# Transformer block: gated linear attention, gated delta net, gated merge, MLP

A Trainium2 kernel in Tile, and a series of changes to it. Each change is traced through the code, then its result is given.

The kernel splits each fp32 operand of its dense products into a high and a low F32R part, and `dense_b` accumulates three products per contraction step in a two-bank PSUM tile from `pmt()`. Work beside the dense products is queued with `at` on an agenda, and each of the eight `tick()` calls in `dense_b` traces the entries that are due. Each `gdn_head` runs three dense products (`psq`, `psv`, `psg`), while the recurrent chain `c0`, `c1`, `c2` of the head before is traced during its 24 ticks. Large SBUF tiles come mostly from tagged slots (30 of `w4`, 8 of `wt`, 4 of `hd`, 2 of `sl`), and small PSUM results from four `pa` banks. Tile adds the semaphores; outside the strict stretches an engine's ready work may be reordered.

## The inputs

The reference program's inputs, by name, type and shape:

~~~text
x: float32 [1, 1024, 1024]
c: float32 [1, 1024]
ada_w: float32 [1, 1024, 6144]
ada_b: float32 [1, 6144]
pre_mix_w: float32 [1, 1024]
post_mix_w: float32 [1, 1024]
pre_mlp_w: float32 [1, 1024]
post_mlp_w: float32 [1, 1024]
w_in: float32 [1, 1024, 9248]
gla_w_lr: float32 [1, 16, 512]
gla_b_lr: float32 [1, 512]
gla_onorm_w: float32 [1, 256]
gdn_conv_w: float32 [1, 4, 3072]
gdn_a_log: float32 [1, 8]
gdn_dt_bias: float32 [1, 8]
gdn_onorm_w: float32 [1, 128]
w_branch_gla: float32 [1, 1024, 1024]
w_branch_gdn: float32 [1, 1024, 1024]
w_out: float32 [1, 1024, 1024]
mlp_w1: float32 [1, 1024, 4096]
mlp_w2: float32 [1, 4096, 1024]
~~~

## The kernel

This version passes the check below. Parts that the changes do not touch are left out, as marked.

~~~python
from contextlib import ExitStack, nullcontext
import concourse.bass as bass
import concourse.tile as tile
from concourse import mybir
from concourse.masks import make_identity
from concourse._compat import with_exitstack
F32 = mybir.dt.float32
F32R = mybir.dt.float32r
I32 = mybir.dt.int32
U32 = mybir.dt.uint32
AF = mybir.ActivationFunctionType
ALU = mybir.AluOpType
PSUM = bass.MemoryType.PSUM
DRAM = bass.MemoryType.DRAM
D = 1024
S = 1024
NT = 8
EPS = 1e-6
C_AQ, C_AK, C_AV, C_AG, C_LR = 0, 512, 1024, 2048, 3072
C_DQ, C_DK, C_DV, C_DG, C_BETA, C_DA, C_MA, C_MD = 3088, 4112, 5136, 6160, 7184, 7192, 7200, 8224
N4, NWT, NHD, NSL = 30, 8, 4, 2
class InOrder:
    def __init__(self, tc, engine):
        self.tc, self.engine, self.strict, self.last, self.recent = tc, engine, False, None, None
# ... lines 25 to 34 left out
    def behind(self):
        return self.tc.issue_after(self.recent)
@with_exitstack
def block_kernel(ctx: ExitStack, tc: tile.TileContext, x, c, ada_w, ada_b, pre_mix_w, post_mix_w,
# ... lines 39 to 44 left out
    cp = ctx.enter_context(tc.tile_pool(name="cp", bufs=1))
    sm = ctx.enter_context(tc.tile_pool(name="sm", bufs=3))
    w4 = ctx.enter_context(tc.tile_pool(name="w4", bufs=1))
    rp = ctx.enter_context(tc.tile_pool(name="rp", bufs=2))
    pm = ctx.enter_context(tc.tile_pool(name="pm", bufs=2, space=PSUM))
    pa = ctx.enter_context(tc.tile_pool(name="pa", bufs=4, space=PSUM))
    dr = ctx.enter_context(tc.tile_pool(name="dr", bufs=1, space=DRAM))
    V, A, G, T = engines = [InOrder(tc, e) for e in (nc.vector, nc.scalar, nc.gpsimd, nc.tensor)]
    DMA, ST = nc.sync, nc.scalar
    uid, last = [0], {}
    def nm(p):
        uid[0] += 1
        return f"{p}{uid[0]}"
    tag_bufs = {"w4": N4, "wt": NWT, "hd": NHD, "sl": NSL}
    def t4(shape=(128, 1024), dt=F32, p="t", tag="w4"):
        return w4.tile(list(shape), dt, tag=tag, name=nm(p), bufs=tag_bufs[tag])
    def pmt():
        return pm.tile([128, 1024], F32, tag="pm", name=nm("pm"))
    def pat(shape=(128, 512)):
        return pa.tile(list(shape), F32, tag="pa", name=nm("pa"))
    def dump(name, src, dst=None):
        if dbg and name in dbg:
            DMA.dma_start(dbg[name] if dst is None else dst(dbg[name]), src)
    def rsqrt(v, n):
        if n == 64:
            r, t = t4((128, n), p="rs"), t4((128, n), p="rt")
        else:
            r, t = small(n, "rs"), small(n, "rt")
        V.tensor_scalar(t.bitcast(I32), v.bitcast(I32), 1, None, ALU.logical_shift_right)
        V.tensor_scalar(r.bitcast(I32), t.bitcast(I32), -1.0, float(0x5F3759DF), ALU.mult, ALU.add)
        V.tensor_scalar(v, v, -0.5, None, ALU.mult)
        for _ in range(3):
            V.tensor_mul(t, r, r)
            V.tensor_mul(t, t, v)
            last["rs"] = V.scalar_tensor_tensor(r, t, 1.5, r, ALU.add, ALU.mult).ins
        return r
    def small(n, p="s", bufs=3, dt=F32):
        return sm.tile([128, n], dt, tag=f"{p}{n}", name=nm(p), bufs=bufs)
    def silu_half(y):
        t = t4(p="si")
        A.activation(t, y, AF.Tanh)
        V.scalar_tensor_tensor(y, t, 1.0, y, ALU.add, ALU.mult)
        return y
    def silu_twice(ps):
        t = t4(p="si")
        A.activation(t, ps, AF.Tanh, scale=0.5)
        for h_ in (slice(0, 512), slice(512, 1024)):
            last["ev"] = V.scalar_tensor_tensor(t[:, h_], t[:, h_], 1.0, ps[:, h_], ALU.add, ALU.mult).ins
        return t
    def sigmoid(dst, src, eng):
        A.activation(dst, src, AF.Tanh, scale=0.5)
        if eng is A:
            A.activation(dst, dst, AF.Copy, scale=0.5, bias=0.5)
        else:
            eng.tensor_scalar(dst, dst, 0.5, 0.5, ALU.mult, ALU.add)
# ... lines 100 to 118 left out
    ident = cp.tile([128, 128], F32, name="ident")
    make_identity(nc, ident)
    onesR = cp.tile([128, 128], F32R, name="onesR")
# ... lines 122 to 125 left out
    raw_lba = rp.tile([128, 8, 32], F32, tag="raw", name=nm("raw"))
    vcol = cp.tile([128, 95], F32, name="vcol")
    ccol = cp.tile([128, 96], F32, name="ccol")
    sh1 = cp.tile([128, 8], F32, name="sh1")
    am1 = cp.tile([128, 8], F32, name="am1")
    sh2 = cp.tile([128, 8], F32, name="sh2")
    am2 = cp.tile([128, 8], F32, name="am2")
    bm1 = cp.tile([128, 8], F32, name="bm1")
    def load_w(w, c0, n=256):
        raw = rp.tile([128, 8, n], F32, tag="raw", name=nm("raw"))
        last["dma"] = DMA.dma_start(raw, w[:, c0:c0 + n].rearrange("(k p) c -> p k c", p=128)).ins
        return raw
    for e in engines:
        e.strict = True
    ssq = cp.tile([128, 8], F32, name="ssq")
    sc = cp.tile([128, 8], F32, name="sc")
    sct = cp.tile([128, 8], F32, name="sct")
# ... lines 143 to 181 left out
    KPE = (0, 2, 2, 1)
    WARM = 14
    accs, pcol = {}, {}
    def ada_pe(p):
        pcol[p] = [pat()[:, 0:1] for _ in range(4)]
        for k in range(KPE[p]):
            for i, o_ in enumerate(pcol[p]):
                T.matmul(o_, araw[(p, k // 2)][:, k % 2, i // 2, (i % 2) * 128:(i % 2 + 1) * 128], sc[:, k:k + 1],
                         start=(k == 0), stop=False)
# ... lines 191 to 244 left out
        def h(E, dst, d):
            if E is A:
                A.activation(dst, xT[d], AF.Identity, scale=am1[:, d:d + 1], bias=sh1[:, d:d + 1])
            else:
                E.tensor_scalar(dst, xT[d], am1[:, d:d + 1], sh1[:, d:d + 1], ALU.mult, ALU.add)
# ... lines 250 to 258 left out
    def rhs_full(H, L):
        def get(k, hf, lo):
            t = L[k] if lo else H[k]
            return t[:, hf * 512:(hf + 1) * 512]
        return get
    h_rhs = rhs_full(hH, hL)
    clock = [0]
    agenda = []
    def at(dt, fn):
        agenda.append((clock[0] + dt, len(agenda) + uid[0] * 100000, fn))
        agenda.sort(key=lambda e: e[:2])
        uid[0] += 1
    def run_due():
        while agenda and agenda[0][0] <= clock[0]:
            fn = agenda.pop(0)[2]
            with tc.issue_after(last["pe"]):
                fn()
    def tick():
        clock[0] += 1
        run_due()
    def flush():
        while agenda:
            tick()
    def conv_w_tile(raw_ap, shape, tag="wt", E=G, src=None):
        wH = t4(shape, F32R, "wH", tag)
        wL = t4(shape, F32R, "wL", tag)
        A.copy(wH, raw_ap)
        if src is None:
            E.tensor_tensor(wL, raw_ap, wH.bitcast(F32), ALU.subtract)
        else:
            A.activation(wL, raw_ap, AF.Copy, scale=-1.0)
            G.dma_start(wL, src, accum_op=ALU.add)
        return wH, wL
    def load_raw(w, c0, n=256):
        return raws0.pop(c0, None) or load_w(w, c0, n)
    def mm3(ps_ap, wh, wl, xh, xl, first, end):
        T.matmul(ps_ap, wh, xh, start=first, stop=False)
        T.matmul(ps_ap, wh, xl, start=False, stop=False)
        last["pe"] = T.matmul(ps_ap, wl, xh, start=False, stop=end).ins
    def dense_k(ps, wH, wL, rhs, k):
        for (wt, lo) in ((wH, 0), (wH, 1), (wL, 0)):
            for hf in range(2):
                last["pe"] = T.matmul(ps[:, hf * 512:(hf + 1) * 512], wt[:, k, :], rhs(k, hf, lo),
                                      start=(k == 0 and wt is wH and lo == 0), stop=(k == 7 and wt is wL)).ins
    plan = [(w_in, C_DK + 128, 128, 8, G)]
    plan += [(w_in, C_DK + 256 + j * 256, 256, 8, G) for j in range(3)]
    plan += [(w_in, c0 + j * 256, 256, 8, V) for c0 in (C_MA, C_MD) for j in range(4)]
    for hh in range(4):
        plan += [(w_in, C_AQ + hh * 128, 128, 8, V), (w_in, C_AK + hh * 128, 128, 8, V),
                 (w_in, C_AV + hh * 256, 256, 4, V), (w_in, C_AG + hh * 256, 256, 8, V)]
    plan += [(w_in, c0 + h * 128, 128, 8, V) for h in range(8) for c0 in (C_DQ, C_DV, C_DG)]
    plan += [(w, j * 256, 256, 8, None) for w in (w_bgla, w_bgdn) for j in range(4)]
    def splits():
        for w, c0, n, kt, E in plan:
            raw = load_raw(w, c0, n)
            if kt == 4:
                yield [conv_w_tile(raw[:, 4 * i:4 * i + 4, :], (128, 4, 256), E=E) for i in range(2)]
            else:
                for i in range(n // 128):
                    c1 = c0 + i * 128
                    src = None if E else w[:, c1:c1 + 128].rearrange("(k p) c -> p k c", p=128)
                    yield conv_w_tile(raw[:, :, i * 128:(i + 1) * 128], (128, 8, 128), E=E, src=src)
        yield None
    ahead = [splits(), None]
    def next_w():
        cur = ahead[1] or next(ahead[0])
        ahead[1] = next(ahead[0])
        return cur
    def dense_b(rhs):
        wH, wL = next_w()
        ps = pmt()
        for k in range(8):
            dense_k(ps, wH, wL, rhs, k)
            tick()
        return ps
    def dense_n(n, rhs):
        for _ in range(n):
            yield dense_b(rhs)
    def first_tiles():
        wS = t4((128, 8, 64), F32R, "wS", "wt")
        A.copy(wS[:, :, 0:32], raw_lba)
        G.tensor_tensor(wS[:, :, 32:64], raw_lba, wS[:, :, 0:32].bitcast(F32), ALU.subtract)
        raw = load_raw(w_in, C_DK)
        wH, wL = [t4((128, 8, 128), F32R, "w0", "wt") for _ in range(2)]
        A.copy(wH, raw)
        pl, pk = pmt(), pmt()
        def mm(k, lo, parts="lk"):
            for part in parts:
                for hf in range(2):
                    hs_ = slice(hf * 512, (hf + 1) * 512)
                    st, sp, r_ = k == 0 and lo == 0, k == 7 and lo == 1, h_rhs(k, hf, lo)
                    if part == "l":
                        T.matmul(pl[:64, hs_], wS[:, k, :], r_, start=st, stop=sp)
                        continue
                    last["pe"] = T.matmul(pk[:, hs_], wH[:, k, :], r_, start=st, stop=False).ins
# ... lines 354 to 360 left out
        ada_part(1)
        G.tensor_tensor(wL, raw, wH.bitcast(F32), ALU.subtract)
        modulate(0)
        mm(0, 0)
# ... lines 365 to 384 left out
        for e in engines:
            e.strict = False
        sb = t4((64, 1024), p="lba")
        sb2 = t4((64, 1024), p="lb2")
        A.copy(sb2, pl[0:64, :])
        V.tensor_copy(sb[0:32], sb2[32:64])
        V.tensor_add(sb[0:32], sb[0:32], sb2[0:32])
        return sb, pk
    lrS = t4((96, 1024), F32R, p="lrS")
    wlrS = t4((96, 512), F32R, p="wlrS")
    ba_d = dr.tile([2, 8, 1024], F32, name="ba_d")
    gc_d = dr.tile([8, 1024], F32, name="gc_d")
    be_d = dr.tile([8, 1024], F32, name="be_d")
    ner_d = dr.tile([8, 1024], F32, name="ner_d")
    dec_d = dr.tile([64], F32, name="dec_d")
    betaC = cp.tile([128, 64], F32, name="betaC")
    rbC = cp.tile([128, 64], F32, name="rbC")
    nbrC = cp.tile([128, 64], F32, name="nbrC")
    gcC = cp.tile([128, 64], F32, name="gcC")
    ksC = cp.tile([128, 64], F32, name="ksC")
    beC = cp.tile([128, 64], F32, name="beC")
    nbrX = cp.tile([128, 32], F32, name="nbrX")
    decB = cp.tile([128, 64], F32, name="decB")
    def gates_small(sb):
        ST.dma_start(ba_d[0], sb[16:24, :])
        ST.dma_start(ba_d[1], sb[24:32, :])
        with tc.issue_after(last["ev"]):
            V.tensor_copy(lrS[0:32], sb[0:32])
            V.tensor_copy(lrS[64:96], sb[0:32])
            V.tensor_tensor(lrS[32:64], sb[0:32], lrS[0:32].bitcast(F32), ALU.subtract)
            wtmp = t4((96, 512), F32R, p="wtmp")
            V.tensor_copy(wtmp, wlr)
            V.tensor_copy(wlrS[0:64], wtmp[0:64].bitcast(F32))
            V.tensor_tensor(wlrS[64:96], wlr[64:96], wtmp[64:96].bitcast(F32), ALU.subtract)
        tmp64 = t4((64, 8, 128), p="s64")
        used = [0]
        def sb64(p):
            used[0] += 1
            return tmp64[:, used[0] - 1, :]
        bt, at = sb64("bt"), sb64("at")
        DMA.dma_start(bt, ba_d[0].rearrange("h (t q) -> (h t) q", q=128))
        DMA.dma_start(at, ba_d[1].rearrange("h (t q) -> (h t) q", q=128))
        al = cp.tile([64, 1], F32, name="al")
        dtb = cp.tile([64, 1], F32, name="dtb")
        with nc.allow_non_contiguous_dma(reason="tiny"):
            DMA.dma_start(al, gdn_a_log.rearrange("o (h u) -> (o h) u", u=1).unsqueeze(1).to_broadcast([8, 8, 1]))
            DMA.dma_start(dtb, gdn_dt_bias.rearrange("o (h u) -> (o h) u", u=1).unsqueeze(1).to_broadcast([8, 8, 1]))
        yield
        beta = sb64("beta")
        with tc.issue_after(last["ev"]):
# ... lines 435 to 437 left out
        A.activation(e, at, AF.Abs)
        A.activation(e, e, AF.Exp, scale=-1.0)
        V.tensor_scalar(u, e, 1.0, None, ALU.add)
        A.activation(l, u, AF.Ln)
        V.tensor_scalar(w, u, -1.0, None, ALU.add)
        V.tensor_tensor(w, e, w, ALU.subtract)
        V.reciprocal(u, u)
        V.tensor_mul(w, w, u)
# ... lines 446 to 454 left out
        dec = cp.tile([64, 1], F32, name="dec")
# ... lines 456 to 470 left out
    kT_d = [dr.tile([128, 1024], F32, name=f"kT_d{h}") for h in range(8)]
    kt_d = [dr.tile([128, 1024], F32, name=f"kt_d{h}") for h in range(8)]
    Dt_d = [dr.tile([128, 1024], F32, name=f"Dt_d{h}") for h in range(8)]
    a21_d = [dr.tile([64, 8, 64], F32, name=f"a21_d{h}") for h in range(8)]
    X_d = dr.tile([128, 64, 64], F32, name="X_d")
    U_d = dr.tile([128, 64, 64], F32, name="U_d")
    def conv(ps, ct):
        y = t4(p="cv")
        A.activation(y, ps, AF.Copy, scale=ccol[:, 3 * 24 + ct:3 * 24 + ct + 1])
        for s in (1, 2, 3):
            last["ev"] = V.scalar_tensor_tensor(y[:, s:], ps[:, :S - s], ccol[:, (3 - s) * 24 + ct:(3 - s) * 24 + ct + 1],
                                                y[:, s:], ALU.mult, ALU.add).ins
        return y
    def r3(t, n=8):
        return t.rearrange("p (t q) -> p t q", t=n)
    def colb(col, n, q=128):
        return col.unsqueeze(2).to_broadcast([col.shape[0], n, q])
    ssK = cp.tile([128, 64], F32, name="ssK")
    quad = cp.tile([128, 4, 32], F32, name="quad")
    for a in range(0, 128, 32):
        V.tensor_copy(quad[a:a + 32], ident[a:a + 32, a:a + 32].unsqueeze(1).to_broadcast([32, 4, 32]))
    QT = 18
    def blocks(dst, src, rows=range(0, 128, 32)):
        for a in rows:
            for b in range(0, 128, 32):
                V.transpose(dst[b:b + 32, :, a:a + 32], src[a:a + 32, :, b:b + 32])
    def token_sums(sq, dst, dt, add=0.0):
        z = {}
        def part(hf):
            if not hf:
                z["t"], z["r"] = t4(p="sqt"), small(32, "sqr", 2)
            h_ = slice(hf * 512, (hf + 1) * 512)
            V.transpose(z["t"][:, h_], sq[:, h_])
            V.reduce_sum(z["r"][:, hf * 16:(hf + 1) * 16], r3(z["t"][:, h_], 16), axis=mybir.AxisListType.X)
# ... lines 505 to 531 left out
    def decay(gr, h):
        with V.behind():
            for t in range(NT):
                V.scalar_tensor_tensor(gr[:, t * 128:(t + 1) * 128], gr[:, t * 128:(t + 1) * 128],
                                       gcC[:, h * 8 + t:h * 8 + t + 1], negmask, ALU.subtract, ALU.add)
        A.activation(gr, gr, AF.Exp)
    def gdn_D(h):
        gr = Dk[h] = t4(p="gr", tag="hd")
        DMA.dma_start(gr, gc_d[h].partition_broadcast(128))
        at(4 if h else 8, lambda: decay(gr, h))
        at(12, lambda: ST.dma_start(Dt_d[h], gr))
    Dk = {}
    def gdn_A(h, kT, dt):
        dt_ = Dk.pop(h)
        a0 = t4(p="a0")
        def gram(hf):
            pt = pat()
            for i in range(4):
                kk = kT[:, (hf * 4 + i) * 128:(hf * 4 + i + 1) * 128]
                T.matmul(pt[:, i * 128:(i + 1) * 128], kk, kk, start=True, stop=True)
            V.tensor_mul(a0[:, hf * 512:(hf + 1) * 512], pt, dt_[:, hf * 512:(hf + 1) * 512])
            if hf:
                at(2, spill)
        def spill():
            a3 = r3(a0)
            xv = X_d[h * 16:(h + 1) * 16].rearrange("(t e) j i -> e j t i", e=2)
            ST.dma_start(xv[0], a3[0:64, :, 0:64])
            ST.dma_start(xv[1], a3[64:128, :, 64:128])
            ST.dma_start(a21_d[h], a3[0:64, :, 64:128])
        at(dt, lambda: gram(0))
        at(dt + 1, lambda: gram(1))
    def key_norms():
        V.tensor_scalar(ssK, ssK, EPS, None, ALU.add)
        r = rsqrt(ssK, 64)
        V.tensor_mul(rbC, r, betaC)
        V.scalar_tensor_tensor(nbrC, rbC, -1.0, r, ALU.mult, ALU.mult)
        V.scalar_tensor_tensor(beC, beC, -1.0, r, ALU.mult, ALU.mult)
        n2 = nbrC.rearrange("p (t e) -> p e t", e=2)
        V.tensor_copy(nbrX[64:128], n2[64:128, 0])
        V.tensor_copy(nbrX[0:64], n2[64:128, 1])
        ps = pat()
        T.transpose(ps[0:64, 0:128], nbrC, ident)
        T.transpose(ps[0:64, 128:256], beC, ident)
        nb = t4((128, 256), p="nbr")
        V.tensor_copy(nb[0:64], ps[0:64, 0:256])
        ST.dma_start(be_d.rearrange("h (t q) -> (h t) q", q=128), nb[0:64, 0:128])
        ST.dma_start(ner_d.rearrange("h (t q) -> (h t) q", q=128), nb[0:64, 128:256])
    def solve():
        RB = 16
        X = [t4((128, RB, 64), p="X") for _ in range(4)]
        nb = small(64, "nb", bufs=1)
        with tc.issue_after(last["dma"]):
            DMA.dma_start(nb, be_d.rearrange("h (u q) -> (h u) q", q=64))
        for b in range(4):
            with tc.issue_after(last["dma"]):
                DMA.dma_start(X[b], X_d[:, b * RB:(b + 1) * RB, :])
        yield
        for b in range(4):
            V.tensor_mul(X[b], X[b], nb.unsqueeze(1).to_broadcast([128, RB, 64]))
            G.affine_select(out=X[b], in_=X[b], compare_op=ALU.is_gt, fill=0.0, base=-b * RB,
                            pattern=[[-1, RB], [1, 64]], channel_multiplier=0)
        yield
        tmp = t4((128, 1024), p="Xt")
        for j in range(1, 63):
            n = 63 - j
            row = X[j // RB][:, j % RB, j + 1:]
            ops, off = [], 0
            for b in sorted(range(4), key=lambda b: (b != (j + 1) // RB, b)):
                m = min((b + 1) * RB, j) - b * RB
                if m <= 0:
                    continue
                tv = tmp[:, off:off + m * n].rearrange("p (a b) -> p a b", a=m)
                off += m * n
                V.tensor_mul(tv, row.unsqueeze(1).to_broadcast([128, m, n]),
                             X[b][:, 0:m, j:j + 1].to_broadcast([128, m, n]))
                ops.append((X[b][:, 0:m, j + 1:], tv))
            for xv, tv in ops:
                V.tensor_add(xv, xv, tv)
            yield
        for b in range(4):
            G.affine_select(out=X[b], in_=X[b], compare_op=ALU.not_equal, fill=1.0, base=-b * RB,
                            pattern=[[-1, RB], [1, 64]], channel_multiplier=0)
            at(3, lambda b=b: ST.dma_start(U_d[:, b * RB:(b + 1) * RB, :], X[b]))
        yield
    Ub = []
    oa_d = [dr.tile([128, 1024], F32, name=f"oa_d{i}") for i in range(8)]
    od_d = [dr.tile([128, 1024], F32, name=f"od_d{i}") for i in range(8)]
    def gdn_head(h):
        U = Ub[h % 2]
        ud = U_d[h * 16:(h + 1) * 16].rearrange("(t e) j i -> e j t i", e=2)
        DMA.dma_start(U[0:64, :, 0:64], ud[0])
        DMA.dma_start(U[64:128, :, 64:128], ud[1])
        a21 = sm.tile([64, 8, 64], F32, tag="a21", name=nm("a21"), bufs=1)
        DMA.dma_start(a21, a21_d[h])
        u22 = t4((64, 4, 64), p="u22")
        DMA.dma_start(u22, ud[1].rearrange("j (t e) i -> e j t i", e=2)[1])
        kT, Dt = t4(p="kT"), t4(p="Dt", tag="hd")
        DMA.dma_start(kT, kT_d[h])
        DMA.dma_start(Dt, Dt_d[h])
        z = {}
        def u1():
            t11 = z["t11"] = t4((64, 8, 64), p="t11")
            lo, hi = slice(0, 32), slice(32, 64)
            for a_ in (lo, hi):
                for b_ in (lo, hi):
                    V.transpose(t11[b_, :, a_], U[a_, :, b_])
        halves = (slice(64, 128), slice(0, 64))
        def u2():
            py = pat()
            for t in range(NT):
                T.matmul(py[halves[t % 2], t // 2 * 64:t // 2 * 64 + 64], a21[:, t, :], z["t11"][:, t, :], start=True, stop=True)
            z["yn"] = t4((128, 4, 64), p="yn")
            V.tensor_tensor(z["yn"], r3(py[:, 0:256], 4), colb(nbrX[:, h * 4:h * 4 + 4], 4, 64), ALU.mult)
        def u3():
            pu = [pat(), pat()]
            for t in range(NT):
                rows, cols = halves[t % 2], halves[1 - t % 2]
                T.matmul(pu[t % 2][cols, t // 2 * 64:t // 2 * 64 + 64], z["yn"][rows, t // 2, :],
                         u22[:, t // 2, :] if t % 2 else U[64:128, t, 64:128], start=True, stop=True)
            for e in range(2):
                A.copy(U.rearrange("p (t e) q -> p e t q", e=2)[0:64, e, :, 64:128], r3(pu[e][halves[1 - e], 0:256], 4))
        at(5, u1)
        at(9, u2)
        at(11, u3)
        psq = dense_b(h_rhs)
        q = silu_half(conv(psq, h))
        vq = small(8, "vq")
        qj = t4(p="qj")
        attT = t4(p="attT")
        def att(hf):
            pt = pat()
            for i in range(4):
                sl = slice((hf * 4 + i) * 128, (hf * 4 + i + 1) * 128)
                T.matmul(pt[:, i * 128:(i + 1) * 128], kT[:, sl], q[:, sl], start=True, stop=True)
            V.tensor_mul(attT[:, hf * 512:(hf + 1) * 512], pt, Dt[:, hf * 512:(hf + 1) * 512])
        at(6, lambda: att(0))
        at(7, lambda: att(1))
        at(8, lambda: A.activation(qj, q, AF.Square))
        token_sums(qj, vq, QT, EPS)
        ktok, eg = t4(p="kt", tag="hd"), t4(p="eg")
        DMA.dma_start(ktok, kt_d[h])
        DMA.dma_start(eg, gc_d[h].partition_broadcast(128))
        ke = t4(p="ke")
        DMA.dma_start(ke, ner_d[h].partition_broadcast(128))
        if h == 7:
            oa_s.plan(range(9, 17), 8)
        at(5, lambda: V.tensor_tensor(ke, kT, ke, ALU.mult))
        psv = dense_b(h_rhs)
        A.activation(eg, eg, AF.Exp)
        vv = silu_half(conv(psv, 16 + h))
        V.tensor_tensor(eg, q, eg, ALU.mult)
        qd = eg
        psg = dense_b(h_rhs)
        sg = silu_twice(psg)
        ob = t4(p="ob")
        so = small(8, "so")
        c = {"st": None}
        def c0(t):
            sl = slice(t * 128, (t + 1) * 128)
            pv = c["pv"] = pat()
            T.matmul(pv[:, 0:128], vv[:, sl], ident, start=True, stop=(t == 0), is_transpose=True)
            if t:
                T.matmul(pv[:, 0:128], ke[:, sl], c["st"], start=False, stop=True)
            rs = c["rs"] = sm.tile([128, 128], F32, tag="rs", name=nm("rs"), bufs=2)
            A.activation(rs, pv[:, 0:128], AF.Copy, scale=rbC[:, h * 8 + t:h * 8 + t + 1])
        def c1(t):
            pv = c["pv"][:, 128:256]
            T.matmul(pv, U[:, t, :], c["rs"], start=True, stop=True)
            v2 = c["vn"] = sm.tile([128, 256], F32, tag="gst", name=nm("vn"), bufs=3)
            if t < NT - 1:
                A.activation(v2[:, 0:128], pv, AF.Copy, scale=ksC[:, h * 8 + t:h * 8 + t + 1])
            A.copy(v2[:, 128:256], pv)
        def c2(t):
            sl = slice(t * 128, (t + 1) * 128)
            i, hf, st, vs, vn = t % 4, t // 4, c["st"], c["vn"][:, 0:128], c["vn"][:, 128:256]
            if t < NT - 1:
                pS = c["pv"][:, 256:384]
                T.matmul(pS, ktok[:, sl], vs, start=True, stop=True)
                sn = c["st"] = sm.tile([128, 128], F32, tag="st", name=nm("st"), bufs=3)
                if t:
                    V.scalar_tensor_tensor(sn, st, decB[:, h * 8 + t:h * 8 + t + 1], pS, ALU.mult, ALU.add)
                else:
                    A.copy(sn, pS)
            if i == 0:
                c["po"] = pat()
            po = c["po"]
            T.matmul(po[:, i * 128:(i + 1) * 128], attT[:, sl], vn, start=True, stop=(t == 0))
            if t:
                T.matmul(po[:, i * 128:(i + 1) * 128], qd[:, sl], st, start=False, stop=True)
            if i == 3:
                for i in range(4):
                    t_ = hf * 4 + i
                    A.activation(ob[:, t_ * 128:(t_ + 1) * 128], po[:, i * 128:(i + 1) * 128], AF.Square,
                                 accum_out=so[:, t_:t_ + 1])
                A.copy(ob[:, hf * 512:(hf + 1) * 512], po)
            if t == NT - 1:
                V.tensor_scalar(so, so, 1.0 / 128, None, ALU.mult)
                V.scalar_tensor_tensor(so, vq, 128.0 * EPS, so, ALU.mult, ALU.add)
                rf = rsqrt(so, 8)
                V.tensor_tensor(r3(ob), r3(ob), colb(rf, 8), ALU.mult)
        obT = t4(p="obT")
        def fin(q):
            blocks(r3(obT), r3(ob), (32 * q,))
            if q == 3:
                V.scalar_tensor_tensor(sg, obT, don, sg, ALU.mult, ALU.mult)
                at(2, lambda: ST.dma_start(od_d[h], sg))
                dump("odT", sg, lambda t: t[h * 128:(h + 1) * 128, :])
        for t in range(NT):
            at(3 * t, lambda t=t: c0(t))
            at(3 * t + 1, lambda t=t: c1(t))
            at(3 * t + 2, lambda t=t: c2(t))
        for q in range(4):
            at((28, 29, 36, 38)[q], lambda q=q: fin(q))
    smask = [None]
    gatt = []
    gates = {}
    def gla_gate(hh):
        b, m = t4(p="b"), t4(p="zm")
        def lr(hf):
            pz, hs_ = pat(), slice(hf * 512, (hf + 1) * 512)
            T.matmul(pz, wlrS[:, hh * 128:(hh + 1) * 128], lrS[:, hs_], start=True, stop=True)
            A.activation(b[:, hs_], pz, AF.Abs, bias=blr[:, hh:hh + 1])
            V.tensor_scalar(m[:, hs_], pz, blr[:, hh:hh + 1], 0.0, ALU.add, ALU.min)
        def decays():
            A.activation(b, b, AF.Exp, scale=-1.0)
            A.activation(b, b, AF.Ln, bias=1.0)
            G.tensor_tensor(m, m, b, ALU.subtract)
            V.tensor_tensor_scan(b, smask[0], m, 0.0, ALU.mult, ALU.add)
            A.activation(m, b, AF.Exp, scale=1.0 / 16)
            A.activation(b, b, AF.Exp, scale=-1.0 / 16)
            dec = small(16, "gdec")
            V.tensor_copy(dec, m.rearrange("p (t q) -> p t q", q=64)[:, :, 63])
            gates[hh] = m, b, dec
# ... lines 765 to 767 left out
    def gla_head(hh):
# ... lines 769 to 776 left out
        V.tensor_tensor(ks.rearrange("p (t q) -> p t q", q=64), ki.rearrange("p (t q) -> p t q", q=64),
                        colb(dec, 16, 64), ALU.mult)
        at_, d2 = gatt[0], dec.rearrange("p (t e) -> p t e", e=2)
        d12 = small(8, "d12")
# ... lines 781 to 840 left out
        def state(t):
# ... lines 842 to 845 left out
            sn = c["st"] = sm.tile([128, 256], F32, tag="gst", name=nm("gst"), bufs=3)
# ... lines 847 to 897 left out
    sig_d = [[dr.tile([128, 1024], F32, name=f"sg_d{i}_{j}") for j in range(8)] for i in range(2)]
    def branch_gate(i):
        for j, ps in enumerate(dense_n(8, h_rhs)):
            s_ = t4(p="sig")
            sigmoid(s_, ps, A)
            at(4, lambda s_=s_, j=j: ST.dma_start(sig_d[i][j], s_))
            yield
    gw_d = [dr.tile([1024], F32, name=f"gw_d{i}") for i in range(2)]
    ADA = ((2048, 16, 72, None), (3072, 24, None, sh2), (4096, 32, None, am2), (5120, 40, 80, None))
    adat = {}
    def ada_rest(n):
        i, k = divmod(n, 8)
        raw = t4(p="araw", tag="sl")
        with tc.issue_after(last["dma"]):
            DMA.dma_start(raw, ada_w[k * 128:(k + 1) * 128, ADA[i][0]:ADA[i][0] + 1024])
        at(8, lambda: ada_sum(i, k, raw))
    def ada_sum(i, k, raw):
        with V.behind():
            if k == 0:
# ... lines 917 to 936 left out
    def ada_row(i, g):
        ps, row = pat(), sm.tile([128, 256], F32, tag="gst", name=nm("grow"), bufs=3)[:, 0:128]
        T.transpose(ps[0:8, 0:128], g, ident)
        V.tensor_copy(row[0:8], ps[0:8, 0:128])
        ST.dma_start(gw_d[i // 3].rearrange("(r p) -> r p", p=128), row[0:8])
    sb_lba, pk0 = first_tiles()
    cmask = cp.tile([128, 128], U32, name="cmask")
    negmask = cp.tile([128, 128], F32, name="negmask")
# ... lines 945 to 954 left out
    def key_tiles():
        with tc.issue_after(G.last), tc.issue_after(A.last):
            ahead[1] = next(ahead[0])
        yield pk0
        yield from dense_n(7, h_rhs)
# ... lines 960 to 988 left out
    class Split:
        def __init__(self, srcs, tags):
            self.srcs, self.tags, self.F, self.H, self.L = srcs, tags, {}, [], []
        def load(self, k):
            f = self.F[k] = t4(p="os", tag=self.tags[k % len(self.tags)])
            DMA.dma_start(f, self.srcs[k])
        def split(self, k):
            f = self.F.pop(k)
            self.H.append(t4(dt=F32R, p="oH"))
            self.L.append(t4(dt=F32R, p="oL"))
            A.copy(self.H[k], f)
            V.tensor_tensor(self.L[k], f, self.H[k].bitcast(F32), ALU.subtract)
        def plan(self, ticks, ahead):
            for k, dt in enumerate(ticks):
                at(max(dt - ahead, 0), lambda k=k: self.load(k))
                at(dt, lambda k=k: self.split(k))
        def rhs(self):
            while len(self.H) < 8:
                tick_free()
            return rhs_full(self.H, self.L)
    def tick_free():
        clock[0] = max(clock[0], agenda[0][0])
        run_due()
    for i in range(2):
        u_ = t4((128, 8, 128), p="U")
        G.memset(u_, 0.0)
        Ub.append(u_)
    oa_s, od_s = Split(oa_d, ("sl", "sl", "hd", "wt")), Split(od_d, ("hd",))
    for h in range(8):
        gdn_head(h)
    def load_sig(i, j):
        s_ = t4(p="sl", tag="sl")
        DMA.dma_start(s_, sig_d[i][j])
        return s_
    za = []
    for j, ps in enumerate(dense_n(8, oa_s.rhs())):
        if j == 5:
            od_s.plan((6, 8, 10, 12, 13, 14, 15, 16), 4)
        s_ = load_sig(0, j)
        z_ = t4(p="za")
# ... lines 1029 to 1032 left out
    for j, ps in enumerate(dense_n(8, od_s.rhs())):
# ... lines 1034 to 1037 left out
        for kp, hf in {1: ((0, 0), (0, 1)), 3: ((1, 0), (1, 1)), 5: ((2, 0),), 7: ((3, 0), (2, 1), (3, 1))}.get(j, ()):
            H = mH[kp][hf] = t4((128, 2, 512), F32R, "mH")
            L = mL[kp][hf] = t4((128, 2, 512), F32R, "mL")
            for i in range(2):
                z_ = za[2 * kp + i][:, hf * 512:(hf + 1) * 512]
                V.tensor_copy(H[:, i, :], z_)
                V.tensor_tensor(L[:, i, :], z_, H[:, i, :].bitcast(F32), ALU.subtract)
    wo = []
    for k2 in range(4):
        raw = rp.tile([128, 2, 1024], F32, tag="raw", name=nm("raw"))
        DMA.dma_start(raw, w_out[k2 * 256:(k2 + 1) * 256, :].rearrange("(k p) c -> p k c", p=128))
        for i in range(2):
            wo.append(conv_w_tile(raw[:, i, :], (128, 1024), "wt" if k2 < 2 else "w4", V))
    gw1 = t4(p="gw1", tag="hd")
    DMA.dma_start(gw1, gw_d[0].partition_broadcast(128))
    flush()
    LD = InOrder(tc, nc.sync)
# ... lines 1055 to 1057 left out
    HALF = (slice(0, 512), slice(512, 1024))
    FULL = slice(0, 1024)
    def tt(E, o, a, b, op):
        return E.tensor_tensor(o, a, b, op)
    def pair_tile(p, tag="w4", dt=F32):
        return t4((128, 2, 512), dt, p, tag)
    F = [[None] * 4 for _ in range(2)]
    ops = {}
    def split_op(key, src, kps=(0, 1), tag="w4"):
        for kp in kps:
            H, L = ops[key, kp] = [pair_tile("o" + key, tag, F32R) for _ in range(2)]
            A.copy(H, src[kp])
            tt(V, L, src[kp], H.bitcast(F32), sub)
# ... lines 1071 to 1075 left out
        def norm1():
            V.tensor_scalar(v, v, 1.0 / D, EPS, ALU.mult, ALU.add)
            r = rsqrt(v, 1)
            V.scalar_tensor_tensor(xr, z, r, xr, ALU.mult, ALU.add)
            dump("x1", xr, lambda y: y[t * 128:(t + 1) * 128, :])
        def norm2():
            V.tensor_scalar(v2, v2, 1.0 / D, EPS, ALU.mult, ALU.add)
            r = rsqrt(v2, 1)
            V.tensor_scalar(xh, xr, r, None, ALU.mult)
# ... lines 1085 to 1102 left out
    def load_x(t):
        xr = t4(p="xr", tag="sl")
        LD.dma_start(xr, x[t * 128:(t + 1) * 128, :])
        return xr
    NG = 16
    NC_ = 8
    y_d = [dr.tile([7, 128, 2, 512], F32, name=f"y_d{c}") for c in range(NC_)]
    u_d = [dr.tile([128, 512], F32, name=f"u_d{g}") for g in range(NG)]
    def mmc(ps, w, m, start, stop, cont):
        last["pe"] = T.matmul(ps, w, m, start=start, stop=stop, skip_group_check=cont).ins
    def prod1(ps, w, key, first):
        for k in range(4):
            H, L = ops[key, k // 2]
# ... lines 1116 to 1121 left out
    def w_high(src):
        w = t4((128, 2, 4, 128), F32R, "w1", "wt")
        A.copy(w[:, 0], src)
        return w
    def w_low(w, src):
        tt(V, w[:, 1], src, w[:, 0].bitcast(F32), sub)
    raw1, ring = {}, []
    def load_pass1(g):
        if len(ring) < 2 and g % 2 == 0:
            ring.append(rp.tile([128, 2, 8, 128], F32, tag="raw", name=nm("raw")))
        raw1[g] = ring[g % 4 // 2][:, g % 2]
        LD.dma_start(raw1[g], mlp_w1[:, g * 256:g * 256 + 128].rearrange("(k p) c -> p k c", p=128))
    w1 = {}
    def prep_pass1(g, k, dt):
        src = raw1[g][:, 4 * k:4 * k + 4, :]
        def high():
            w1[g, k] = w_high(src)
        at(dt, high)
        at(dt + 1, lambda: w_low(w1[g, k], src))
    xrs = {0: load_x(0)}
    for t in range(NT):
# ... lines 1143 to 1160 left out
        for k in range(8):
            H, L = mH[k // 2][hf][:, k % 2, to:to + 128], mL[k // 2][hf][:, k % 2, to:to + 128]
# ... lines 1163 to 1168 left out
    def t_ops():
        b11, b21, b12, b22 = [F[hf][2 * kh:2 * kh + 2] for hf in range(2) for kh in range(2)]
        def cast(key, src, kp, tag="w4"):
            ops[key, kp] = [pair_tile("o" + key, tag, F32R) for _ in range(2)]
            A.copy(ops[key, kp][0], src[kp])
        def low(key, src, kp):
            H, L = ops[key, kp]
            tt(V, L, src[kp], H.bitcast(F32), sub)
# ... lines 1177 to 1188 left out
    def some(n):
        for _ in range(min(n, len(todo))):
            todo.pop(0)()
    raw2 = {}
    def load_pass2(g, parts=None):
        parts = parts or (rp.tile([128, 8, 256], F32, tag="raw", name=nm("raw")),)
        n = 8 // len(parts)
        raw2[g] = [parts[k // n][:, k % n:k % n + 4] for k in (0, 4)]
        for i, r_ in enumerate(parts):
            LD.dma_start(r_, mlp_w1[i * n * 128:(i + 1) * n * 128, g * 256:(g + 1) * 256].rearrange("(k p) c -> p k c", p=128))
    w2p = {}
    def prep_pass2(g):
        raw = raw2[g]
        q = {(i, k): raw[k][:, :, i * 128:(i + 1) * 128] for i in range(2) for k in range(2)}
        def high(key, src):
            w2p[g, key] = w_high(src)
        def low(key, src):
            w_low(w2p[g, key], src)
        return [lambda: tt(V, q[1, 0], q[1, 0], q[1, 1], add),
# ... lines 1208 to 1215 left out
    def load_uy(g):
        uy = uys[g] = pair_tile("uy")
        LD.dma_start(uy[:, 0], u_d[g])
        LD.dma_start(uy[:, 1], y_d[g // 2][0, :, g % 2, :])
# ... lines 1220 to 1222 left out
    def store(dst, src):
        at(2, lambda: LD.dma_start(dst, src))
# ... lines 1225 to 1258 left out
    BANK = {"P6": "b", "P5": "c", "P3": "c", "P7": "d", "P4": "d"}
# ... lines 1260 to 1271 left out
    def relu2(t):
        A.activation(t, t, AF.Relu)
        A.activation(t, t, AF.Square)
# ... lines 1275 to 1296 left out
        def put(s0, src):
            LD.dma_start(y_d[c][s0:s0 + src.shape[1], :, e, :].rearrange("s p q -> p s q"), src)
# ... lines 1299 to 1307 left out
    def product1(g, key):
        s_ = state[g]
        prod1(s_[BANK[key]], w2p.pop((g, key)), OPS1[key], key not in ("P3", "P4"))
        at(0, lambda: done(g, key))
    GROUPS = ((0,), (1, 2), (3, 4), (5, 6))
    ORD = ("P1", "P2", "P5", "P3", "P6", "P7", "P4")
    SLOT = {"P1": 0, "P2": 1, "P4": 2, "P5": 3, "P6": 4, "P7": 5, "P3": 6}
    seq = [(gi, key, c) for gi, grp in enumerate(GROUPS) for key in ORD for c in grp]
    yo, wop, wb = {}, {}, {}
    def load_w2(c, top):
        if top:
            r_ = rp.tile([128, 2, 1024], F32, tag="raw", name=nm("raw"))
# ... lines 1320 to 1325 left out
    def load_y(n):
        _, key, c = seq[n]
        H, L = yo[n] = pair_tile("yH", "w4", F32R), pair_tile("yL", "w4", F32R)
        LD.dma_start(L.bitcast(F32), y_d[c][SLOT[key]])
    def high_y(n):
        H, L = yo[n]
        A.copy(H, L.bitcast(F32))
    def low_y(n):
        H, L = yo[n]
        tt(V, L, L.bitcast(F32), H.bitcast(F32), sub)
    WSRC = {"P1": "11", "P2": "21", "P5": "12", "P3": "22", "P6": "12", "P7": "11", "P4": "21"}
    def sum_w(n):
        _, key, c = seq[n]
        o, a, b = {"P5": ("12", "12", "11"), "P6": ("12", "22", "12"), "P7": ("11", "12", "11"),
                   "P4": ("21", "21", "12")}.get(key, (None,) * 3)
        if o:
            tt(V, wb[c, o], wb[c, a], wb[c, b], sub)
    def high_w(n):
        _, key, c = seq[n]
        H, L = wop[n] = pair_tile("w2", "wt", F32R), pair_tile("w2", "wt", F32R)
        A.copy(H, wb[c, WSRC[key]])
    def low_w(n):
        _, key, c = seq[n]
        H, L = wop[n]
        tt(V, L, wb[c, WSRC[key]], H.bitcast(F32), sub)
    def stage(n, offs, fn):
        if n + offs < len(seq):
            fn(n + offs)
# ... lines 1354 to 1361 left out
    LOADY = 4
# ... lines 1363 to 1407 left out
    def read1(i):
        a_ = big[i // 2][:, HALF[i % 2]].unsqueeze(1).to_broadcast([128, 2, 512])
        for t in (i, 4 + i):
            d_ = yacc[t].rearrange("p (a b) -> p a b", a=2)
            tt(V, d_, a_, d_, add)
    banks = {}
    def last_ops():
        c = NC_ - 1
        def yb(s0):
            H, L = yo["e", s0] = pair_tile("yH", "w4", F32R), pair_tile("yL", "w4", F32R)
            LD.dma_start(L.bitcast(F32), y_d[c][s0])
        def yh(s0):
            high_y(("e", s0))
        def yl(s0):
            low_y(("e", s0))
        def wh(key, tag):
            H, L = wop["e", key] = pair_tile("w2", tag, F32R), pair_tile("w2", tag, F32R)
            A.copy(H, wb[c, key])
        def wl(key):
            H, L = wop["e", key]
            tt(V, L, wb[c, key], H.bitcast(F32), sub)
        def gate():
            gw2[0] = t4(p="gw2", tag="sl")
            LD.dma_start(gw2[0], gw_d[1].partition_broadcast(128))
# ... lines 1432 to 1497 left out
    YS = {(0, 0): 0, (0, 1): 1, (1, 0): 3, (1, 1): 2}
    flush()
    for t in range(NT):
# ... lines 1501 to 1503 left out
        for cfs in ((0,), (1,)) if end else ((0, 1),):
            for a_ in range(2):
                H, L = yo["e", YS[hf, a_]]
# ... lines 1507 to 1513 left out
_INS = ['x', 'c', 'ada_w', 'ada_b', 'pre_mix_w', 'post_mix_w', 'pre_mlp_w', 'post_mlp_w', 'w_in', 'gla_w_lr',
        'gla_b_lr', 'gla_onorm_w', 'gdn_conv_w', 'gdn_a_log', 'gdn_dt_bias', 'gdn_onorm_w', 'w_branch_gla',
        'w_branch_gdn', 'w_out', 'mlp_w1', 'mlp_w2']
_OUTS = [((1, 1024, 1024), 'float32')]
def kernel(**inputs):
# ... lines 1519 to 1525 left out
    for name in _INS:
        a = _np.ascontiguousarray(inputs[name])
        arrays[f"in_{name}_dram"] = a
        args.append(nc.dram_tensor(f"in_{name}_dram", a.shape, _mybir.dt.from_np(a.dtype), kind="ExternalInput").ap())
    for i, (shape, dtype) in enumerate(_OUTS):
        dt = _mybir.dt.from_np(_np.dtype(dtype))
        args.append(nc.dram_tensor(f"out_{i}_dram", shape, dt, kind="ExternalOutput").ap())
# ... lines 1533 to 1537 left out
~~~

## The check

Each version is built for the chip and then run in the instruction-level simulator with its race detector on. The run must end, and the outputs must be finite and agree with the reference within bounds. A version can fail by a data race (a PSUM bank conflict among them), a semaphore race, a deadlock, NaN or inf, wrong values, a read of memory that it has not written, or a refusal by the build. The simulator fills memory that was never written with NaN and refuses most reads of bytes that still belong to an earlier tile. Tile gives a tile its slot at its first write; tiles of one tag take their slots in the order in which the code first writes them, while other ready work may be reordered; a deadlock over slots is found when the kernel is built.

## Change 1, to the kernel above

~~~diff
--- before.py
+++ after.py
@@ -635,21 +635,18 @@
             for a_ in (lo, hi):
                 for b_ in (lo, hi):
                     V.transpose(t11[b_, :, a_], U[a_, :, b_])
-        halves = (slice(64, 128), slice(0, 64))
         def u2():
             py = pat()
             for t in range(NT):
-                T.matmul(py[halves[t % 2], t // 2 * 64:t // 2 * 64 + 64], a21[:, t, :], z["t11"][:, t, :], start=True, stop=True)
-            z["yn"] = t4((128, 4, 64), p="yn")
-            V.tensor_tensor(z["yn"], r3(py[:, 0:256], 4), colb(nbrX[:, h * 4:h * 4 + 4], 4, 64), ALU.mult)
+                T.matmul(py[64:128, t * 64:(t + 1) * 64], a21[:, t, :], z["t11"][:, t, :], start=True, stop=True)
+            z["yn"] = t4((128, 8, 64), p="yn")
+            V.tensor_tensor(z["yn"][64:128], py[64:128, :].rearrange("p (t q) -> p t q", t=8),
+                            colb(nbrC[64:128, h * 8:h * 8 + 8], 8, 64), ALU.mult)
         def u3():
-            pu = [pat(), pat()]
+            pu = pat()
             for t in range(NT):
-                rows, cols = halves[t % 2], halves[1 - t % 2]
-                T.matmul(pu[t % 2][cols, t // 2 * 64:t // 2 * 64 + 64], z["yn"][rows, t // 2, :],
-                         u22[:, t // 2, :] if t % 2 else U[64:128, t, 64:128], start=True, stop=True)
-            for e in range(2):
-                A.copy(U.rearrange("p (t e) q -> p e t q", e=2)[0:64, e, :, 64:128], r3(pu[e][halves[1 - e], 0:256], 4))
+                T.matmul(pu[0:64, t * 64:(t + 1) * 64], z["yn"][64:128, t, :], U[64:128, t, 64:128], start=True, stop=True)
+            A.copy(U[0:64, :, 64:128], pu[0:64, :].rearrange("p (t q) -> p t q", t=8))
         at(5, u1)
         at(9, u2)
         at(11, u3)
~~~

The change puts all eight blocks of `u2` in `py[64:128]` and all eight of `u3` in one `pu[0:64]`, scaling by `nbrC` and reading `U` in place of `nbrX` and `u22`. Two things are to be checked: whether each `start=True` matmul leaves the other blocks of its bank intact, and whether `nbrC[64:128]` and `U[64:128, t, 64:128]` supply the right factors for odd and even `t`.

Each matmul of the new `u2` and `u3` carries `start=True, stop=True` and owns 64 columns; eight times 64 fp32 values are 2048 bytes, one bank. The Trainium skill's PSUM page says that `first_mm` clears the written bits of the bank over the quadrants written, and leaves the data. No `start=False` matmul writes `py` or `pu`, so finished blocks stay. All 512 columns of `py[64:128]` and `pu[0:64]` are written, and no other rows are read.

`nbrX[64:128]` was copied from `n2[64:128, 0]` and `nbrX[0:64]` from `n2[64:128, 1]`, so block `t` of either parity was scaled by rows 64 to 127 of `nbrC` column `h * 8 + t`. The new `colb` reads that column directly. `u22` held the odd blocks of `ud[1]`, and `DMA.dma_start(U[64:128, :, 64:128], ud[1])` has loaded all eight.

Both operands of `u3` lie on partitions 64 to 127, as they did for even `t`. Rows 0 to 63 of `yn` are neither written nor read. `yn` takes 2 KiB of a 4 KiB slot, and `u3` uses one `pa` bank where it used two.

Verdict: it passes the check.

Result: the version passed the check.

## Change 2, to the kernel above

~~~diff
--- before.py
+++ after.py
@@ -306,12 +306,25 @@
     for hh in range(4):
         plan += [(w_in, C_AQ + hh * 128, 128, 8, V), (w_in, C_AK + hh * 128, 128, 8, V),
                  (w_in, C_AV + hh * 256, 256, 4, V), (w_in, C_AG + hh * 256, 256, 8, V)]
-    plan += [(w_in, c0 + h * 128, 128, 8, V) for h in range(8) for c0 in (C_DQ, C_DV, C_DG)]
+    plan += [(w_in, c0 + h * 128, 128, 8, E) for h in range(8) for c0, E in ((C_DQ, (1, 6)), (C_DV, (1, 7)), (C_DG, (2, 4)))]
     plan += [(w, j * 256, 256, 8, None) for w in (w_bgla, w_bgdn) for j in range(4)]
+    def conv_w_later(raw_ap, shape, dh, dl):
+        w = [None, None]
+        def high():
+            w[0] = t4(shape, F32R, "wH", "wt")
+            A.copy(w[0], raw_ap)
+        def low():
+            w[1] = t4(shape, F32R, "wL", "wt")
+            V.tensor_tensor(w[1], raw_ap, w[0].bitcast(F32), ALU.subtract)
+        at(dh, high)
+        at(dl, low)
+        return w
     def splits():
         for w, c0, n, kt, E in plan:
             raw = load_raw(w, c0, n)
-            if kt == 4:
+            if type(E) is tuple:
+                yield conv_w_later(raw, (128, 8, 128), *E)
+            elif kt == 4:
                 yield [conv_w_tile(raw[:, 4 * i:4 * i + 4, :], (128, 4, 256), E=E) for i in range(2)]
             else:
                 for i in range(n // 128):
@@ -1014,6 +1027,8 @@
         G.memset(u_, 0.0)
         Ub.append(u_)
     oa_s, od_s = Split(oa_d, ("sl", "sl", "hd", "wt")), Split(od_d, ("hd",))
+    for e in (T, V, A):
+        e.last, e.strict = e.recent, True
     for h in range(8):
         gdn_head(h)
     def load_sig(i, j):
~~~

The change defers the `C_DQ`, `C_DV` and `C_DG` weight splits to agenda ticks through `conv_w_later`, and makes `T`, `V` and `A` strict before the `gdn_head` loop. Two things are to be checked: whether `high` and `low` have both filled `w` before `dense_b` unpacks it, and whether no instruction of the three ordered engines waits for a slot that only a later one frees.

`next_w` returns `ahead[1]` and at once pulls the following entry, so inside the loop a list from `conv_w_later` exists one `dense_b` before `wH, wL = next_w()` unpacks it. Eight ticks lie between, and the offsets are 1 and 6, 1 and 7, 2 and 4. Both entries are filled by then.

Let C be the clock after head 0's `psg`. After head 1's `psv` it is C+16, and `silu_half` issues `A.activation(t, y, AF.Tanh)`. All 30 `w4` slots have owners written earlier: two `Ub`; 16 of `hH` and `hL`, too large for the SBUF outside the tagged slots; head 0's `attT`, `eg`, `ke`, `vv`, `sg`, `ob`; head 1's `attT`, `eg`, `ke`, `vv`, `q`, `qj`.

`V`'s next step, `V.scalar_tensor_tensor(y, t, 1.0, y, ALU.add, ALU.mult)`, reads `t`. The multiply that last reads `q`, the transpose of `qj` and the `sn` of c2(5), due at C+17, come later on `V`. c0(6) lacks that `sn` and holds `T`, so c0(7), c2(7) and `fin` cannot release head 0's six, nor can head 1's chain begin. The remaining 18 are read again by later heads. The circle is closed at `t`.

Verdict: it deadlocks.

Result: the version deadlocked.

~~~text
DeadlockException: Deadlock detected!
Tile a211278_7031 (needed by I-7032, InstDMACopy from kernel.py::638) is waiting for a slot of tag 'a21' of pool 'sm' (bufs=1); all of that tag's slots are held by a211154_6609.
Tile raw1199_6756 (needed by I-6757, InstDMACopy from kernel.py::136) is waiting for a slot of tag 'raw' of pool 'rp' (bufs=2); all of that tag's slots are held by raw1104_6492, raw1161_6617.
Tile kt1195_6750 (needed by I-6752, InstDMACopy from kernel.py::685) is waiting for a slot of tag 'hd' of pool 'w4' (bufs=4); all of that tag's slots are held by Dt1157_6614, aacc1045_6222, kt1074_6340, kt965_5963.
[cut]
~~~

## Change 3, to the kernel above

~~~diff
--- before.py
+++ after.py
@@ -617,13 +617,17 @@
     oa_d = [dr.tile([128, 1024], F32, name=f"oa_d{i}") for i in range(8)]
     od_d = [dr.tile([128, 1024], F32, name=f"od_d{i}") for i in range(8)]
     def gdn_head(h):
+        begin = clock[0]
+        def on(t, fn):
+            at(begin + t - clock[0], fn)
         U = Ub[h % 2]
         ud = U_d[h * 16:(h + 1) * 16].rearrange("(t e) j i -> e j t i", e=2)
         DMA.dma_start(U[0:64, :, 0:64], ud[0])
         DMA.dma_start(U[64:128, :, 64:128], ud[1])
         a21 = sm.tile([64, 8, 64], F32, tag="a21", name=nm("a21"), bufs=1)
         DMA.dma_start(a21, a21_d[h])
-        u22 = t4((64, 4, 64), p="u22")
+        uw = t4((128, 16, 64), p="uw")
+        t11, yn, u22 = uw[0:64, 0:8, :], uw[:, 8:12, :], uw[0:64, 12:16, :]
         DMA.dma_start(u22, ud[1].rearrange("j (t e) i -> e j t i", e=2)[1])
         kT, Dt = t4(p="kT"), t4(p="Dt", tag="hd")
         DMA.dma_start(kT, kT_d[h])
@@ -1014,6 +1018,8 @@
         G.memset(u_, 0.0)
         Ub.append(u_)
     oa_s, od_s = Split(oa_d, ("sl", "sl", "hd", "wt")), Split(od_d, ("hd",))
+    for e in (T, V, A, G):
+        e.last, e.strict = e.recent, True
     for h in range(8):
         gdn_head(h)
     def load_sig(i, j):
~~~

The change makes `u22` a slice of a new `w4` tile `uw`, defines views `t11` and `yn` and a helper `on`, and makes `T`, `V`, `A` and `G` strict before the `gdn_head` loop. Two things are to be checked: whether the four engines' code order leaves no wait on a slot or result that comes later, and whether `u1`, `u2` and `u3` read only bytes already written.

Head 0's chain is queued at clock C with c2(5) due at C+17, and head 1's `psq` and `psv` end at C+16. There `silu_half(conv(psv, 16 + h))` writes a new `w4` tile `t`. Before it in code order stand 2 `Ub`, 16 `hH` and `hL` (64 KiB, for which SBUF has no room outside the tagged slots), head 0's `attT`, `eg`, `ke`, `vv`, `sg`, `ob`, and head 1's `attT`, `eg`, `ke`, `vv`, `q`, `qj`: 30 tiles for `N4` = 30.

`A` stands at the Tanh that writes `t`, and `V` at the `scalar_tensor_tensor` that reads it. Behind that on `V` are `V.tensor_tensor(eg, q, eg, ALU.mult)`, the transpose of `qj` and c2(5)'s `sn`. `T` waits for `sn` in c0(6), ahead of c0(7) and c2(7), so neither head's six are freed, and the other 18 tiles are kept for later heads. No slot can come to `t`.

`uw` is 16 × 64 × 4 = 4096 bytes, one slot, finished with `u3` at C+11. The DMA fills the `u22` slice that `u3` reads; `u1` makes its own `t11`, `u2` writes `z["yn"]`, and `on` is never called. Those reads hold; the build stops over `t`.

Verdict: it deadlocks.

Result: the version deadlocked.

~~~text
DeadlockException: Deadlock detected!
Tile a211258_7031 (needed by I-7032, InstDMACopy from kernel.py::628) is waiting for a slot of tag 'a21' of pool 'sm' (bufs=1); all of that tag's slots are held by a211140_6609.
Tile raw1183_6756 (needed by I-6757, InstDMACopy from kernel.py::136) is waiting for a slot of tag 'raw' of pool 'rp' (bufs=2); all of that tag's slots are held by raw1092_6492, raw1147_6617.
Tile kt1179_6750 (needed by I-6752, InstDMACopy from kernel.py::676) is waiting for a slot of tag 'hd' of pool 'w4' (bufs=4); all of that tag's slots are held by Dt1143_6614, aacc1036_6224, kt1064_6340, kt961_5963.
[cut]
~~~
